# A change to a kernel

A Trainium2 kernel in raw Bass. Each change is traced through the code before it is run; then its result is given, and at the end why.

## The inputs

From the reference program:

~~~python
D_MODEL = 1024
BATCH = 1
SEQ = 1024
DEPTH = 1
ML_H = 4
ML_HD = D_MODEL // 8
ML_W = ML_H * ML_HD
ML_CONV = 4
ML_CHUNK = 64
ATT_H = 8
ATT_KV = 2
ATT_HD = 64
ATT_W = ATT_H * ATT_HD
WINDOW = 128
ATT_BLOCK = WINDOW
ROPE_THETA = 10000.0
MIX_W = ML_W + ATT_W
IN_COLS = 4 * ML_W + 2 * ML_H + ATT_W + 2 * ATT_KV * ATT_HD
D_FF = 2816
FFN_CONV = 3
N_MOD = 6
RMS_EPS = 1e-6
HEAD_DIM = 64
N_Q_HEADS = 8
N_KV_HEADS = 2
Q_PER_KV = N_Q_HEADS // N_KV_HEADS
ATTN_WIDTH = N_Q_HEADS * HEAD_DIM
KV_WIDTH = N_KV_HEADS * HEAD_DIM
ROPE_PAIRS = HEAD_DIM // 4
Q_BLOCK = 128
POOL_WINDOWS = (2, 4, 8, 16)
N_POOL_GROUPS = len(POOL_WINDOWS)
POOL_WIDTH = D_MODEL - ATTN_WIDTH
POOL_GROUP_DIM = POOL_WIDTH // N_POOL_GROUPS
MIX_WIDTH = ATTN_WIDTH + POOL_WIDTH
IN_WIDTH = ATTN_WIDTH + 2 * KV_WIDTH + POOL_WIDTH
D_FF_2 = ((8 * D_MODEL // 3 + 255) // 256) * 256
GRID_W = 64
EPS = 1e-6
_drawn_inputs = setup_inputs
def setup_inputs(seed=0):
    out = dict(first_inputs(seed))
    for name, value in second_inputs(seed + 1).items():
        if name != "x":
            out[name + "_2"] = value
    return out
def setup_inputs(seed=0):
    import zlib
    import numpy as np
    out = dict(_drawn_inputs(seed))
    spreads = {}
    factors = {'pre_mix_g': 3.751,
     'ml_conv_b': 8.0,
     'ml_i_b': 200.0,
     'ml_norm_g': 7.46,
     'attn_sinks': 8.0,
     'attn_norm_g': 4.042,
     'post_mix_g': 3.787,
     'pre_ffn_g': 2.773,
     'ffn_conv_b': 6.994,
     'post_ffn_g': 3.962,
     'norm1_g_2': 2.774,
     'q_norm_g_2': 8.0,
     'k_norm_g_2': 8.0,
     'pool_b_2': 6.442,
     'pool_scale_2': 3.127,
     'norm2_g_2': 7.709}
    for name, (base, spread) in spreads.items():
        noise = np.random.default_rng([zlib.crc32(name.encode()), seed]).standard_normal(out[name].shape)
        drawn = base * np.exp(spread * noise) if base else spread * noise
        out[name] = __import__('jax').numpy.asarray(drawn.astype(out[name].dtype))
    for name, factor in factors.items():
        out[name] = (out[name] * factor).astype(out[name].dtype)
    return out
~~~

## The kernel

This version passes the check below. Parts that the changes do not touch are left out, as marked.

~~~python
import math
from contextlib import ExitStack
import concourse.bass as bass
from concourse import mybir
F32 = mybir.dt.float32
F32R = mybir.dt.float32r
ALU = mybir.AluOpType
ACT = mybir.ActivationFunctionType
AX = mybir.AxisListType
P = 128
D = 1024
T = 1024
DK = D // P
NB = T // P
HALF = 512
FF = 2816
FT = FF // P
ML_H = 4
# ... lines 19 to 30 left out
N_FF = 3 * FT
# ... lines 32 to 49 left out
    def __init__(self, off, i=None, per=0):
        self.off, self.i, self.per = off, i, per
    def __add__(self, k):
        return At(self.off + k, self.i, self.per)
    def val(self, mul=1, add=0):
        return self.off * mul + add if self.i is None else self.i * (self.per * mul) + (self.off * mul + add)
# ... lines 56 to 68 left out
    def __init__(self, eng, sem, start):
        self.eng, self.sem, self.n, self.box = eng, sem, start[0], start
# ... lines 71 to 74 left out
    def wait(self, back=0):
# ... lines 76 to 80 left out
def block_kernel(nc, a, out):
    ctx = ExitStack()
    with ctx:
        def sb(name, shape, dt=F32):
            return ctx.enter_context(nc.sbuf_tensor(name, shape, dt))
        sems, cleared = {}, []
        def sem(name):
            if name not in sems:
                sems[name] = cleared.pop() if cleared else ctx.enter_context(nc.semaphore(name))
            return sems[name]
# ... lines 91 to 94 left out
                def _(pool):
                    for n in old:
                        pool.sem_clear(sems[n])
# ... lines 98 to 101 left out
        identF = sb("identF", [P, P])
        onesF = sb("onesF", [P, P])
# ... lines 104 to 107 left out
        selF = sb("selF", [ML_H, ML_H, P])
        small = sb("small", [P, 64])
        identR = sb("identR", [P, P], F32R)
        bandR = sb("bandR", [P, 2, 2 * P], F32R)
        gateR = sb("gateR", [P, 2, DK, 64], F32R)
# ... lines 113 to 118 stand in the diff
        gateF = sb("gateF", [P, DK, 64])
        FREE_KB = 71
        ATT_KB = 6
        with nc.sbuf_tensor("arena_lead", [P, (FREE_KB - 32 - ATT_KB) * 256], F32), \
             nc.sbuf_tensor("query_operand", [P, ATT_KB * 256], F32R) as att_r, \
             nc.sbuf_tensor("hid_hi", [P, 4, T], F32R) as hidhi, \
             nc.sbuf_tensor("hid_lo", [P, 4, T], F32R) as hidlo:
            pass
        arena = sb("arena", [P, FREE_KB * 256])
        def ar(kb, *shape):
            n = 1
            for s in shape:
                n *= s
            v = arena[:, kb * 256:kb * 256 + n]
            if len(shape) == 2:
                return v.rearrange("p (a b) -> p a b", b=shape[1])
            return v
        ps = [ctx.enter_context(nc.psum_tensor(f"ps{i}", [P, T], F32)) for i in range(4)]
        up, down = ps[0:2], ps[2:4]
        x_park = nc.dram_tensor("x_park", (P, DK, T), F32, kind="Internal").ap()
        spill = nc.dram_tensor("spill", (P, 10, T), F32, kind="Internal").ap()
# ... lines 140 to 279 left out
                    def _(pool):
                        pool_prog(pool)
            n_up[0] += n
        def par_col(name, j=0, n=1):
            return par[:, PAR[name] + j:PAR[name] + j + n]
# ... lines 285 to 318 left out
        gbias, eps, sinks_in, csig = small[:, 18:19], small[:, 19:20], small[:, 24:32], small[:, 32:40]
# ... lines 320 to 324 left out
        squares, x_sums = ar(32, DK, T), up[0][:, :]
# ... lines 326 to 478 left out
        LN_EXP, EXP = "natural_log_exp_and_others", "exp_and_others"
# ... lines 480 to 493 left out
            def sp(self, sp):
                if self.park:
                    if self.y is not None:
                        sp.wait_ge(self.x_sum, DK)
                    sp.dma_start(x_park, self.src).then_inc(self.parked, 16)
            def act_rstd(self, act, r):
                nc.scalar.activation(self.rstd[r], self.sums[r], ACT.Ln, bias=eps, scale=1.0 / D).then_inc(self.log_done, 1)
                act.wait_ge(self.log_done, r + 1)
                nc.scalar.activation(self.rstd[r], self.rstd[r], ACT.Exp, scale=-0.5).then_inc(self.rstd_done, 1)
# ... lines 503 to 524 left out
            def pe(self, pe):
                if self.rounds == 2:
                    for k in range(DK):
                        pe.wait_ge(self.sq_done, k + 1)
                        sum_squares(self.sums[1], cbuf[:, k % 2, :], k == 0, k == DK - 1).then_inc(self.sum_done, 1)
# ... lines 530 to 568 left out
        qk, vt = ar(0, DK, T), ar(32, ML_H, T)
        hml = qk[:, 0:ML_H, :]
# ... lines 571 to 575 left out
        late_rows = (6 - ADA_FIRST) * DK
# ... lines 577 to 585 stand in the diff
        tables_in, raw_copied, rotated, rope_step = (sem("rope1_" + x) for x in ("tables", "copied", "rotated", "steps"))
        gate_sum, gate_row, rows_stored = sem("gate_sum"), sem("gate_rows"), sem("gate_rows_stored")
        g_dve, g_act, g_pe = sem("gates_vector"), sem("gates_scalar"), sem("gates_turned")
        gates_out = down[1]
# ... lines 590 to 592 left out
        def chunks(row):
            return row.rearrange("h (c t) -> h c t", t=P)
# ... lines 595 to 600 left out
        with nc.Block("w_in") as block:
# ... lines 602 to 616 left out
            def _(pe):
# ... lines 618 to 636 left out
                for t in range(2, N_IN):
                    pe.wait_ge(up_free, t + 1)
                    product(pe, up[t % 2], At(t))
# ... lines 640 to 651 stand in the diff
                        if seg:
                            pe.wait_ge(late_done, seg)
                        reduce_ada(down[1], seg * DK, late_acc[seg % 2]).then_inc(late_reduced, 1)
            @block.scalar
            def _(act):
# ... lines 657 to 659 left out
                for t in range(N_IN):
# ... lines 661 to 664 left out
                    if kind == "qkv":
                        if t >= 4:
                            act.wait_ge(spilled[t % 4], 16)
                        nc.scalar.activation(c, acc, ACT.Copy).then_inc(up_free, 1)
                        act.wait_ge(up_free, t + 3)
                        act.sem_inc(raw_copied, 1)
                    elif kind == "conv":
                        if t < 10:
                            act.wait_ge(spilled[t % 4], 32 if t >= 8 else 16)
                        nc.scalar.activation(c, acc, ACT.Identity, scale=conv_w(t - 6, 3),
                                             bias=par_col("ml_conv_b", t - 6)).then_inc(tap, 1)
                        act.wait_ge(up_free, t + 3)
# ... lines 677 to 683 stand in the diff
                        act.wait_ge(conv, 8)
                        nc.scalar.activation(c, acc, ACT.Sigmoid).then_inc(up_free, 1)
# ... lines 686 to 691 left out
                    if t == 2:
                        act.wait_ge(g_dve, 4)
# ... lines 694 to 702 left out
            def _(dve):
# ... lines 704 to 747 left out
                for t in range(N_IN):
# ... lines 749 to 758 left out
                    if kind_of(t) == "conv":
                        acc, c = up[t % 2], cbuf[:, t % 4, :]
                        dve.wait_ge(tap, t - 5)
                        for d in (1, 2, 3):
                            if d > 1:
                                dve.wait_ge(conv_step, 2 * (t - 6) + d - 1)
                            nc.vector.scalar_tensor_tensor(out=c[:, d:T], in0=acc[:, 0:T - d], scalar=conv_w(t - 6, 3 - d),
                                                           in1=c[:, d:T], op0=ALU.mult, op1=ALU.add)\
                              .then_inc(up_free if d == 3 else conv_step, 1)
# ... lines 768 to 775 stand in the diff
                        if k:
# ... lines 777 to 780 left out
                    for seg in late_closed(t - 2):
                        dve.wait_ge(late_reduced, seg + 1)
                        modulate(ADA_FIRST + seg, down[1][:, seg * DK:(seg + 1) * DK]).then_inc(late_done, 1)
# ... lines 784 to 788 left out
            def _(pool):
                for t, to in ((0, 8), (1, 9), (2, 4), (3, 5), (4, 6), (5, 7)):
                    if t == 1:
                        pool.wait_ge(raw_copied, 2)
# ... lines 793 to 841 stand in the diff
                    act.wait_ge(c_turned, c + 1)
                    if c >= 2:
# ... lines 844 to 871 stand in the diff
                    if c:
                        pe.wait_ge(c_tokens, c)
                        pe.wait_ge(c_weights, c)
                    for h in range(ML_H):
                        nc.tensor.transpose(ps_k[:, h, :], qk[:, 4 + h, tok(c)], identF[:, :])
                        nc.tensor.transpose(ps_v[:, h, :], vt[:, h, tok(c)], identF[:, :])
                        mm = nc.tensor.matmul(ps_s[:, h, :], qk[:, 4 + h, tok(c)], qk[:, h, tok(c)], start=True, stop=True)
# ... lines 879 to 968 stand in the diff
            t_sq, t_ss, t_log, t_rstd, t_nrm = (sem(name + x) for x in ("_sq", "_ss", "_log", "_rstd", "_normed"))
            t_kvq = sem(name + "_kvq")
            with nc.Block(name) as block:
                @block.sync
                def _(sp):
                    sp.dma_start(cos_t, a["rope"][:, 2 * table, :]).then_inc(t_in, 16)
                    sp.dma_start(sin_t, a["rope"][:, 2 * table + 1, :]).then_inc(t_in, 16)
                    if reload:
                        sp.dma_start(kvq, spill[:, 4:10, :]).then_inc(t_kvq, 16)
# ... lines 978 to 1028 left out
                def _(dve):
                    dve.wait_ge(t_in, 32)
                    for j in range(5):
                        if head_norm:
                            rstd = cbuf[:, 2 + j % 2, :]
                            dve.wait_ge(t_rstd, j + 1)
                            nc.vector.scalar_tensor_tensor(out=kvq[:, j, :], in0=kvq[:, j, :],
                                                           scalar=qg if j < 4 else kg, in1=rstd,
                                                           op0=ALU.mult, op1=ALU.mult).then_inc(t_nrm, 1)
# ... lines 1038 to 1040 left out
                        nc.vector.tensor_tensor(cbuf[:, j % 2, :], down[j % 2][:, :], sin_t, ALU.mult).then_inc(t_sin, 1)
                        nc.vector.tensor_tensor(kvq[:, j, :], kvq[:, j, :], cos_t, ALU.mult).then_inc(t_acc, 1)
                        dve.wait_ge(t_sin, j + 1)
                        dve.wait_ge(t_acc, 2 * j + 1)
                        nc.vector.tensor_tensor(kvq[:, j, :], kvq[:, j, :], cbuf[:, j % 2, :], ALU.add).then_inc(t_acc, 1)
# ... lines 1046 to 1086 stand in the diff
            ptile = ML_H * P
            vblocks = NB + pad // P
# ... lines 1089 to 1109 left out
            S = {x: sem(f"{name}_{x}") for x in (
                "keys", "vturned", "vhi", "vlo", "q_hi", "q_split", "scores", "stat", "neg_max", "exp", "sum", "recip",
                "scaled", "turned", "p_hi", "p_lo", "pv", "out_copy", "out", "band")}
# ... lines 1113 to 1119 stand in the diff
                                                 ACT.Copy).then_inc(S["keys"], 1)
                    for c in range(NB):
                        act.wait_ge(S["vturned"], c + 1)
                        nc.scalar.activation(vall[:, c + pad // P, :, 64:128],
                                             up[c % 2][:, 0:P].rearrange("p (g d) -> p g d", g=2),
                                             ACT.Copy).then_inc(S["vhi"], 1)
# ... lines 1126 to 1144 left out
                def _(pe):
                    for c in range(NB):
                        if c >= 2:
                            pe.wait_ge(S["vlo"], c - 1)
                        nc.tensor.transpose(up[c % 2][:, 0:P], va[:, c * P:(c + 1) * P],
                                            identF[:, :]).then_inc(S["vturned"], 1)
# ... lines 1151 to 1168 left out
            def tokens(n):
                return bass.ds(n.val(P), P)
# ... lines 1171 to 1189 left out
            def gr_closed(n, e):
                if not full:
                    return gr_before(n, e)
                return group_under(n, e) if closes(e) else None
# ... lines 1194 to 1203 stand in the diff
                        tok, q = tokens(n), qsts[n.off % 2]
                        ge(act, S["scores"], unit(n, 0), -per_n)
# ... lines 1206 to 1208 left out
                        nc.scalar.activation(qhi_odd[64:128, :, :], qa[64:128, :, tok], ACT.Copy).then_inc(S["q_hi"], 1)
                    def exponentials(n, e):
# ... lines 1211 to 1217 left out
                        else:
                            for r in range(4):
                                nc.scalar.activation(prob[sl][:, r * wk:(r + 1) * wk], up[sl][:, r * wk:(r + 1) * wk],
                                                     ACT.Exp, scale=SC, bias=st[:, sl, 4 + r:5 + r],
                                                     accum_out=st[:, sl, 8 + r:9 + r])
                            nc.scalar.activation(st[:, sl, 12:16], st[:, sl, 12:16], ACT.Exp).then_inc(S["exp"], 1)
# ... lines 1224 to 1226 left out
                    def body(n, more):
                        for e in range(per_n):
                            if e == 0 and more:
# ... lines 1230 to 1237 stand in the diff
                            for h in range(2):
                                act.wait_ge(S["turned"], u.val(2, h + 1))
                                nc.scalar.activation(half_of(pths[(e // units) % 2], e, h), half_src(h),
# ... lines 1241 to 1252 stand in the diff
                        nc.scalar.activation(otmp[0:64, :], ps_o[side(gr)][64:128, :], ACT.Copy).then_inc(S["out_copy"], 1)
                    query_blocks(act, ahead, body)
                @block.gpsimd
                def _(pool):
                    def band(n):
                        ge(pool, S["pv"], At(2 * n.off, n.i, 2 * n.per), -2)
# ... lines 1259 to 1266 stand in the diff
                        for e in range(per_n):
                            u, sl = unit(n, e), e % 2
                            pool.wait_ge(S["recip"], u.val(add=1))
                            q = 1 if full else 4
                            p = prob[sl].rearrange("p (r k) -> p r k", k=T // q)
                            nc.gpsimd.tensor_tensor(p, p, st[:, sl, 16:16 + q].unsqueeze(2).to_broadcast([P, q, T // q]),
# ... lines 1273 to 1282 stand in the diff
                    def scores(n, e, first=False):
# ... lines 1284 to 1288 left out
                        acc, q = up[e % 2], qsts[n.off % 2]
# ... lines 1290 to 1341 left out
                    def body(n, more):
                        for e in range(per_n):
# ... lines 1344 to 1346 left out
                            if group_under(n, e) is not None:
                                if full:
                                    part = e % units
                                    values(group_under(n, e), 1 - e // units, unit(n, e) + (-1),
# ... lines 1351 to 1360 stand in the diff
                @block.vector
                def _(dve):
# ... lines 1363 to 1404 left out
                    def outputs(n, gr, g):
                        dve.wait_ge(S["out_copy"], gr.val(add=1))
                        for half in range(2):
                            o_ = ps_o[side(gr)][0:64, :].rearrange("p (j s t) -> p j s t", s=2, t=P)[:, :, half, :]
                            t_ = otmp[0:64, :].rearrange("p (j s t) -> p j s t", s=2, t=P)[:, :, half, :]
                            ins = nc.vector.tensor_tensor(qa[64 * half:64 * half + 64, 2 * g:2 * g + 2, tokens(n)],
                                                          o_, t_, ALU.add)
                        ins.then_inc(S["out"], 1)
# ... lines 1413 to 1417 left out
                    def body(n, more):
                        for e in range(per_n):
# ... lines 1420 to 1427 left out
                            if gr is not None and full:
                                outputs(n if e >= units else n + (-1), gr, 1 - e // units)
                            elif gr is not None:
                                outputs(n if e else n + (-1), gr, ((e - 1) // units) % 2)
# ... lines 1432 to 1438 stand in the diff
        class Mix:
            def __init__(self):
                self.squared, self.summed, self.log_done, self.rstd_done = (
                    sem("mix_" + x) for x in ("squares", "sums", "logs", "rstd"))
                self.product = sem("mix_products")
                self.op_hi, self.op_lo = sem("mix_hi"), sem("mix_lo")
            def tile(self, j):
                return hml[:, j, :] if j < 4 else qa[:, j - 4, :]
            def sp(self, sp):
                pass
# ... lines 1449 to 1465 left out
            def pe(self, pe):
                for j in range(4):
                    pe.wait_ge(self.squared, j + 1)
                    sum_squares(down[1], cbuf[:, j, :], j == 0, j == 3).then_inc(self.summed, 1)
# ... lines 1470 to 1517 left out
        def feed_forward(name, base, y, conv_gelu, lead, x_again=None, y_squares=None):
            u0 = n_up[0]
            F = {x: sem(f"{name}_{x}") for x in ("tap", "step", "conv", "act", "prod", "phi", "plo", "dsum", "dfree", "zero")}
# ... lines 1521 to 1673 left out
                            dve.sem_inc(F["prod"], 1)
# ... lines 1675 to 1679 left out
                            nc.vector.tensor_tensor(cb(p, 1), cb(p, 1), cb(p, 0), ALU.mult).then_inc(F["prod"], 1)
# ... lines 1681 to 1730 left out
                    def _(pool):
                        add_squares(pool, y_squares[0], y_squares[1])
# ... lines 1733 to 1748 left out
            def __init__(self):
                self.loaded, self.given, self.step, self.mean = (
                    sem("pool_" + x) for x in ("in", "given", "steps", "means"))
                self.product, self.biased = sem("pool_out"), sem("pool_bias")
            def sp(self, sp):
                sp.dma_start(edge_t, a["edge"]).then_inc(self.loaded, 16)
                sp.dma_start(pool_wt, a["pool_w_2"][0].rearrange("g c d -> c g d")).then_inc(self.loaded, 16)
# ... lines 1756 to 1816 left out
            def __init__(self):
                self.op_hi, self.op_lo = sem("mix2_hi"), sem("mix2_lo")
            def tile(self, j):
                return qa[:, j, :] if j < 4 else pool_u[:, j - 4, :]
            def sp(self, sp):
                pass
            def pe(self, pe):
                pass
# ... lines 1825 to 1853 left out
        o_turn, o_copy, o_out = sem("out_turned"), sem("out_copied"), sem("out_stored")
# ... lines 1855 to 1858 left out
            def _(pe):
                for b in range(NB):
                    if b >= 2:
                        pe.wait_ge(o_copy, b - 1)
                    for k in range(DK):
                        mm = nc.tensor.transpose(up[b % 2][:, k * P:(k + 1) * P], xt[:, k, b * P:(b + 1) * P], identF[:, :])
                    mm.then_inc(o_turn, 1)
            @block.scalar
            def _(act):
                for b in range(NB):
                    act.wait_ge(o_turn, b + 1)
                    nc.scalar.activation(rows[:, b, :], up[b % 2][:, :], ACT.Copy).then_inc(o_copy, 1)
            @block.sync
            def _(sp):
                for b in range(NB):
                    sp.wait_ge(o_copy, b + 1)
                    sp.dma_start(out_v[b], rows[:, b, :]).then_inc(o_out, 16)
                sp.wait_ge(o_out, 16 * NB)
# ... lines 1877 to 1888 left out
    row = ((t // 64).astype(f)[None, :] * inv[:, None]).astype(f)
    col = ((t % 64).astype(f)[None, :] * inv[:, None]).astype(f)
    two = _np.tile(_np.concatenate([row, row, col, col]), (2, 1))
# ... lines 1892 to 1912 left out
~~~

## The check

Each version is built for the chip and then run in the instruction-level simulator with its race detector on. The run must end, and the outputs must be finite and agree with the reference within bounds. A version can fail by a data race, a semaphore race, a deadlock, NaN or inf, wrong values, a read of memory that it has not written, or a refusal by the build. The simulator fills memory that was never written with NaN and refuses most reads of bytes that still belong to an earlier tile. The race detector takes semaphore waits and drains, with what follows from them, as order. Queue order serves between TensorE's matmuls and transposes, except in the row-tile case below; on another engine it does not order a compute instruction's write after an earlier compute instruction's read, whatever the distance. It also counts as data races, when nothing orders them, two engines on one PSUM bank and 32-partition quadrant, reads included; two matmuls from different row tiles of one tiling mode into one bank and quadrant; and two Pool instructions in which different Q7 cores both read or both write the same 16 partitions, the cores being counted from each operand's start partition. A wait on an engine's compute instruction covers its earlier compute instructions. Most reads of SBUF or PSUM bytes last written under another tensor's name are refused, padding included.

## Change 1, to the kernel above

~~~diff
--- before.py
+++ after.py
@@ -113,6 +113,8 @@
         raw = sb("raw", [P, RAW, D])
         whi = sb("whi", [P, RING, D], F32R)
         wlo = sb("wlo", [P, RING, D], F32R)
+        with nc.sbuf_tensor("chunk_work", [P, DK * T], F32) as chunk_work:
+            pass
         hhi = sb("hhi", [P, DK, T], F32R)
         hlo = sb("hlo", [P, DK, T], F32R)
         cbuf = sb("cbuf", [P, 4, T])
@@ -577,9 +579,11 @@
         LATE_FROM = 8
         row_z, row_i, row_a, row_w, row_m, row_c = (
             arena[0:ML_H, kb * 256:kb * 256 + T] for kb in (32, 36, 40, 44, 60, 64))
-        cols = sb("key_columns", [P, 2, NB, ML_H])
+        col_space = gateF[:, :, :].rearrange("p a b -> p (a b)")
+        cols = col_space[:, 0:P].rearrange("p (a c h) -> p a c h", a=4, h=ML_H)
+        decay = col_space[:, P:P + ML_H * NB].rearrange("p (h c) -> p h c", c=NB)
         m0 = small[0:ML_H, 44:52]
-        rows_dram = nc.dram_tensor("gate_rows", (3, ML_H, T), F32, kind="Internal").ap()
+        rows_dram = nc.dram_tensor("gate_rows", (ML_H, T), F32, kind="Internal").ap()
         KEY_SCALE = math.log(float(P) ** -0.5)
         tap, conv, conv_step = sem("ml_tap"), sem("ml_conv"), sem("ml_conv_step")
         spilled = [sem(f"spilled{i}") for i in range(4)]
@@ -640,12 +644,15 @@
                     if 2 <= t <= 6:
                         rotate(t - 2)
                     if t == 6:
-                        pe.wait_ge(g_act, 4)
-                        for i, row in enumerate((row_i, row_z)):
+                        pe.wait_ge(g_act, 5)
+                        for i, row in enumerate((row_i, row_z, row_w, row_m)):
                             for c in range(NB):
                                 at = (i * NB + c) * ML_H
-                                mm = nc.tensor.transpose(gates_out[:, at:at + ML_H], row[:, c * P:(c + 1) * P],
-                                                         identF[0:ML_H, 0:ML_H])
+                                nc.tensor.transpose(gates_out[:, at:at + ML_H], row[:, c * P:(c + 1) * P],
+                                                    identF[0:ML_H, 0:ML_H])
+                        for h in range(ML_H):
+                            mm = nc.tensor.matmul(gates_out[:, P + h * NB:P + (h + 1) * NB], selF[:, h, :],
+                                                  chunks(row_w)[:, :, P - 1], start=True, stop=True)
                         mm.then_inc(g_pe, 1)
                     for seg in late_closed(t - 1):
                         pe.wait_ge(late_added, (seg + 1) * DK)
@@ -677,7 +684,7 @@
                         nc.scalar.activation(qk[:, t - 6, :], c, ACT.Silu).then_inc(conv, 1)
                     elif kind == "v":
                         if t == 14:
-                            act.wait_ge(rows_stored, 48)
+                            act.wait_ge(rows_stored, 16)
                             act.wait_ge(g_pe, 1)
                         nc.scalar.activation(vt[:, t - 14, :], acc, ACT.Copy).then_inc(up_free, 1)
                     else:
@@ -768,8 +775,9 @@
                     if t == 7:
                         dve.wait_ge(g_pe, 1)
                         nc.vector.tensor_copy(cols[:, :, :, :].rearrange("p a c h -> p (a c h)"),
-                                              gates_out[:, 0:2 * NB * ML_H]).then_inc(g_dve, 1)
-                        dve.wait_ge(rows_stored, 48)
+                                              gates_out[:, 0:P])
+                        nc.vector.tensor_copy(decay[:, :, :].rearrange("p h c -> p (h c)"),
+                                              gates_out[:, P:P + ML_H * NB]).then_inc(g_dve, 1)
                     for m in late_at(t):
                         k, seg = m % DK, m // DK
                         dve.wait_ge(late_loaded[m % 3], 16 * (m // 3 + 1))
@@ -793,49 +801,82 @@
                     else:
                         pool.wait_ge(rope_step, 3 * ROPED.index(t) + 3)
                     pool.dma_start(spill[:, to, :], cbuf[:, t % 4, :]).then_inc(spilled[t % 4], 16)
-                pool.wait_ge(g_act, 5)
-                for r, row in enumerate((row_a, row_w, row_m)):
-                    pool.dma_start(rows_dram[r], row).then_inc(rows_stored, 16)
+                pool.wait_ge(g_dve, 8)
+                pool.dma_start(rows_dram, row_a).then_inc(rows_stored, 16)
                 for t in range(18, N_IN):
                     pool.wait_ge(up_free, t + 3)
                     pool.dma_start(spill[:, t - 18, :], cbuf[:, t % 4, :]).then_inc(spilled[t % 4], 16)
-                pool.wait_ge(rows_stored, 48)
+                pool.wait_ge(rows_stored, 16)
                 for i in range(4):
                     pool.wait_ge(spilled[i], 16 * (3 if i < 2 else 2))
         n_up[0] += N_IN
         def heads(v, width=P):
             return v.rearrange("p (h t) -> p h t", t=width)
-        queries, weights_, key_tok, value_tok, value_w, bc_a, bc_w, bc_m = ([None, None] for _ in range(8))
-        for i in range(2):
-            queries[i], weights_[i] = heads(cbuf[:, i, 0:512]), heads(cbuf[:, i, 512:1024])
-            key_tok[i] = heads(cbuf[:, 2, 512 * i:512 * i + 512])
-            value_w[i] = heads(ar(48 + 4 * i, 1024), 2 * P)
-            bc_a[i], bc_w[i], bc_m[i] = (heads(ar(56 + 6 * i + 2 * r, 512)) for r in range(3))
-        value_tok = [heads(ar(68, 512)), heads(gateF[:, :, :].rearrange("p a b -> p (a b)"))]
-        state = heads(cbuf[:, 3, :], 2 * P)
-        ps_num, ps_den, ps_s = heads(up[0][:, 0:512]), up[1][:, 0:512], heads(up[1][:, 512:1024])
-        ps_k, ps_v, ps_u = heads(down[0][:, 0:512]), heads(down[0][:, 512:1024]), down[1]
+        VA = P + 1
+        work_at = [0]
+        def work(*shape):
+            n, at = math.prod(shape), work_at[0]
+            work_at[0] += n
+            v = chunk_work[:, at:at + n]
+            return v.rearrange("p (a b) -> p a b", b=shape[1]) if len(shape) == 2 else v
+        weights_, key_tok, gate_tok = ([work(ML_H, P) for _ in range(2)] for _ in range(3))
+        value_tok, value_w, numer = ([work(ML_H, VA) for _ in range(2)] for _ in range(3))
+        state, squares_c = work(ML_H, VA), work(ML_H, P)
+        stats = [[work(ML_H) for _ in range(6)] for _ in range(2)]
+        row_bc = ar(48, ML_H, T)
+        ps_heads = [up[h // 2][:, (h % 2) * HALF:(h % 2) * HALF + 3 * VA].rearrange("p (a b) -> p a b", b=VA)
+                    for h in range(ML_H)]
+        ps_k, ps_v = heads(down[0][:, 0:512]), heads(down[0][:, 512:1024])
+        ps_s, ps_t = heads(down[1][:, 0:512]), heads(down[1][:, 512:1024])
         qa = ar(16, 4, T)
         ka, va = ar(32, T), ar(36, T)
         kvq = ar(16, 6, T)
-        rows_in = [sem("chunk_rows0"), sem("chunk_rows1")]
-        c_turned, c_tokens, c_arg, c_exp, c_query, c_weights, c_ones = (
-            sem("chunk_" + x) for x in ("turned", "tokens", "exponents", "exps", "queries", "weights", "decays"))
-        c_main, c_update, c_read, c_den, c_den_free, c_state, c_zero, c_done, kvq_in = (
-            sem("chunk_" + x) for x in ("outputs", "update", "read", "den", "den_free", "state", "zero", "done", "kvq"))
+        rows_in, gate_in, kvq_in = sem("chunk_rows"), sem("chunk_gates"), sem("chunk_kvq")
+        c_turned, c_tokens, c_arg, c_exp, c_weights, c_values, c_gain = (
+            sem("chunk_" + x) for x in ("turned", "tokens", "exponents", "exps", "weights", "values", "gains"))
+        c_inter, c_main, c_update, c_out = (sem("chunk_" + x) for x in ("inter", "outputs", "update", "out_turned"))
+        c_state, c_zero, c_num, c_den, c_sq, c_var, c_log, c_rstd, c_scaled, c_done = (
+            sem("chunk_" + x) for x in ("state", "zero", "numerators", "den", "squares", "var", "logs", "rstd", "scaled",
+                                        "done"))
         with nc.Block("ml_chunks") as block:
             def tok(c):
                 return slice(c * P, (c + 1) * P)
             @block.sync
             def _(sp):
-                for c in range(NB):
-                    if c >= 2:
-                        sp.wait_ge(c_done, c - 1)
-                    for r, v in enumerate((bc_a, bc_w, bc_m)):
-                        sp.dma_start(v[c % 2], rows_dram[r][:, tok(c)].partition_broadcast(P)).then_inc(rows_in[c % 2], 16)
+                for c in range(0, NB, 2):
+                    two = slice(c * P, (c + 2) * P)
+                    sp.dma_start(row_bc[:, :, two], rows_dram[:, two].partition_broadcast(P)).then_inc(rows_in, 16)
+                    if c == 0:
+                        for b in range(2):
+                            sp.dma_start(gate_tok[b], spill[:, 0:4, tok(b)]).then_inc(gate_in, 16)
+                for c in range(2, NB):
+                    sp.wait_ge(c_done, c - 1)
+                    sp.dma_start(gate_tok[c % 2], spill[:, 0:4, tok(c)]).then_inc(gate_in, 16)
                 sp.wait_ge(c_turned, NB)
                 sp.dma_start(kvq, spill[:, 4:10, :]).then_inc(kvq_in, 16)
                 sp.wait_ge(kvq_in, 16)
+            @block.gpsimd
+            def _(pool):
+                def values(c):
+                    pool.wait_ge(c_tokens, c + 1)
+                    if c >= 2:
+                        pool.wait_ge(c_update, c - 1)
+                    nc.gpsimd.tensor_tensor(value_w[c % 2], value_tok[c % 2],
+                                            cols[:, 1, c, :].unsqueeze(2).to_broadcast([P, ML_H, VA]),
+                                            ALU.mult).then_inc(c_values, 1)
+                def gains_of(c):
+                    pool.wait_ge(gate_in, 16 * (c + 1))
+                    nc.gpsimd.tensor_tensor(gate_tok[c % 2], gate_tok[c % 2],
+                                            par_col("ml_norm_g", 0, 4).unsqueeze(2).to_broadcast([P, ML_H, P]),
+                                            ALU.mult).then_inc(c_gain, 1)
+                nc.gpsimd.memset(value_tok[0][:, :, P:VA], 1.0)
+                nc.gpsimd.memset(value_tok[1][:, :, P:VA], 1.0).then_inc(c_zero, 1)
+                pool.wait_ge(c_zero, 2)
+                values(0)
+                gains_of(0)
+                for c in range(1, NB):
+                    values(c)
+                    gains_of(c)
             @block.scalar
             def _(act):
                 def tokens(c):
@@ -844,28 +885,36 @@
                         act.wait_ge(c_update, c - 1)
                         act.wait_ge(c_main, c - 1)
                     nc.scalar.activation(key_tok[c % 2], ps_k, ACT.Copy)
-                    nc.scalar.activation(value_tok[c % 2], ps_v, ACT.Copy)
-                    for h in range(ML_H):
-                        ins = nc.scalar.activation(value_w[c % 2][:, h, 0:P], ps_v[:, h, :], ACT.Identity,
-                                                   scale=cols[:, 1, c, h:h + 1])
-                    ins.then_inc(c_tokens, 1)
+                    nc.scalar.activation(value_tok[c % 2][:, :, 0:P], ps_v, ACT.Copy).then_inc(c_tokens, 1)
                 def exponentials(c):
                     act.wait_ge(c_arg, c + 1)
                     w = weights_[c % 2]
                     for h in range(ML_H):
                         ins = nc.scalar.activation(w[:, h, :], w[:, h, :], ACT.Exp, bias=cols[:, 0, c, h:h + 1])
                     ins.then_inc(c_exp, 1)
+                def squares_of(c):
+                    act.wait_ge(c_num, c + 1)
+                    for h in range(ML_H):
+                        ins = nc.scalar.activation(squares_c[:, h, :], numer[c % 2][:, h, 0:P], ACT.Square,
+                                                   accum_out=stats[c % 2][1][:, h:h + 1])
+                    ins.then_inc(c_sq, 1)
+                def rstd(c):
+                    v = stats[c % 2][2]
+                    act.wait_ge(c_var, 2 * c + 2)
+                    nc.scalar.activation(v, v, ACT.Ln, bias=eps, scale=1.0 / P).then_inc(c_log, 1)
+                    act.wait_ge(c_log, c + 1)
+                    nc.scalar.activation(v, v, ACT.Exp, scale=-0.5).then_inc(c_rstd, 1)
                 nc.scalar.preload_act_table_set(LN_EXP)
-                exponentials(0)
                 tokens(0)
                 tokens(1)
+                exponentials(0)
                 for c in range(NB):
                     if c + 1 < NB:
                         exponentials(c + 1)
-                    act.wait_ge(c_main, c + 1)
-                    nc.scalar.activation(hml[:, :, tok(c)], ps_num, ACT.Copy).then_inc(c_read, 1)
+                    squares_of(c)
                     if c + 2 < NB:
                         tokens(c + 2)
+                    rstd(c)
             @block.tensor
             def _(pe):
                 def turn(c):
@@ -879,90 +928,130 @@
                     mm.then_inc(c_turned, 1)
                 def update(c):
                     pe.wait_ge(c_tokens, c + 1)
-                    pe.wait_ge(c_ones, c + 1)
+                    pe.wait_ge(c_values, c + 1)
                     if c:
                         pe.wait_ge(c_state, c)
                     for h in range(ML_H):
-                        mm = nc.tensor.matmul(ps_u[:, h * 256:h * 256 + 256], key_tok[c % 2][:, h, :],
-                                              value_w[c % 2][:, h, :], start=True, stop=True)
+                        mm = nc.tensor.matmul(ps_heads[h][:, 2, :], key_tok[c % 2][:, h, :], value_w[c % 2][:, h, :],
+                                              start=True, stop=True)
                     mm.then_inc(c_update, 1)
                 def outputs(c):
+                    if c:
+                        pe.wait_ge(c_state, c)
+                        pe.wait_ge(c_num, c)
+                    else:
+                        pe.wait_ge(c_zero, 2)
+                    for h in range(ML_H):
+                        mm = nc.tensor.matmul(ps_heads[h][:, 1, :], qk[:, h, tok(c)], state[:, h, :], start=True, stop=True)
+                    mm.then_inc(c_inter, 1)
                     pe.wait_ge(c_weights, c + 1)
-                    pe.wait_ge(c_query, c + 1)
                     pe.wait_ge(c_tokens, c + 1)
+                    for h in range(ML_H):
+                        mm = nc.tensor.matmul(ps_heads[h][:, 0, :], weights_[c % 2][:, h, :], value_tok[c % 2][:, h, :],
+                                              start=True, stop=True)
+                    mm.then_inc(c_main, 1)
+                def turn_back(c):
+                    pe.wait_ge(c_scaled, c + 1)
                     if c:
-                        pe.wait_ge(c_read, c)
-                        pe.wait_ge(c_den_free, c)
-                        pe.wait_ge(c_state, c)
-                    else:
-                        pe.wait_ge(c_zero, 1)
-                    w, q = weights_[c % 2], queries[c % 2]
+                        pe.wait_ge(c_done, c)
                     for h in range(ML_H):
-                        nc.tensor.matmul(ps_num[:, h, :], value_tok[c % 2][:, h, :], w[:, h, :], start=True, stop=False)
-                        nc.tensor.matmul(ps_num[:, h, :], state[:, h, 0:P], q[:, h, :], start=False, stop=True)
-                    nc.tensor.matmul(ps_den, onesF[:, :], w.rearrange("p h t -> p (h t)"), start=True, stop=False,
-                                     skip_group_check=True)
-                    for h in range(ML_H):
-                        mm = nc.tensor.matmul(heads(ps_den)[:, h, :], state[:, h, P:2 * P], q[:, h, :], start=False,
-                                              stop=(h == ML_H - 1), skip_group_check=True)
-                    mm.then_inc(c_main, 1)
+                        mm = nc.tensor.transpose(ps_t[:, h, :], numer[c % 2][:, h, 0:P], identF[:, :])
+                    mm.then_inc(c_out, 1)
                 turn(0)
+                turn(1)
                 update(0)
-                turn(1)
                 for c in range(NB):
                     outputs(c)
                     if c + 2 < NB:
                         turn(c + 2)
                     if c + 1 < NB:
                         update(c + 1)
+                    if c:
+                        turn_back(c - 1)
+                turn_back(NB - 1)
             @block.vector
             def _(dve):
                 def exponents(c):
-                    dve.wait_ge(rows_in[c % 2], 48 * (c // 2 + 1))
+                    dve.wait_ge(rows_in, 16 * (c // 2 + 1))
                     if c >= 2:
                         dve.wait_ge(c_main, c - 1)
-                    nc.vector.tensor_tensor(weights_[c % 2], bc_a[c % 2],
+                    nc.vector.tensor_tensor(weights_[c % 2], row_bc[:, :, tok(c)],
                                             causal[:, :].unsqueeze(1).to_broadcast([P, ML_H, P]), ALU.add).then_inc(c_arg, 1)
-                    nc.vector.tensor_tensor(queries[c % 2], qk[:, 0:4, tok(c)], bc_w[c % 2], ALU.mult).then_inc(c_query, 1)
-                    if c >= 2:
-                        dve.wait_ge(c_update, c - 1)
-                    nc.vector.tensor_copy(value_w[c % 2][:, :, P:2 * P],
-                                          cols[:, 1, c, :].unsqueeze(2).to_broadcast([P, ML_H, P])).then_inc(c_ones, 1)
                 def weigh(c):
                     dve.wait_ge(c_exp, c + 1)
                     dve.wait_ge(c_turned, c + 1)
                     nc.vector.tensor_tensor(weights_[c % 2], weights_[c % 2], ps_s, ALU.mult).then_inc(c_weights, 1)
-                nc.vector.memset(cbuf[:, 3, :], 0.0).then_inc(c_zero, 1)
-                exponents(0)
-                exponents(1)
-                weigh(0)
-                dve.wait_ge(c_zero, 1)
-                for c in range(NB):
-                    if c + 1 < NB:
-                        weigh(c + 1)
-                    w, m = bc_w[c % 2], bc_m[c % 2]
-                    m_flat = m.rearrange("p h t -> p (h t)")
+                def new_state(c):
                     dve.wait_ge(c_update, c + 1)
-                    dve.wait_ge(c_main, c + 1)
+                    dve.wait_ge(c_inter, c + 1)
                     if c:
                         dve.wait_ge(c_state, c)
                     for h in range(ML_H):
                         ins = nc.vector.scalar_tensor_tensor(out=state[:, h, :], in0=state[:, h, :],
-                                                             scalar=w[:, h, P - 1:P],
-                                                             in1=ps_u[:, h * 256:h * 256 + 256], op0=ALU.mult,
-                                                             op1=ALU.add)
+                                                             scalar=decay[:, h, c:c + 1], in1=ps_heads[h][:, 2, :],
+                                                             op0=ALU.mult, op1=ALU.add)
                     ins.then_inc(c_state, 1)
-                    nc.vector.tensor_tensor(m_flat, ps_den, m_flat, ALU.max).then_inc(c_den, 1)
-                    dve.wait_ge(c_den, 3 * c + 1)
-                    nc.vector.scalar_tensor_tensor(out=m_flat, in0=ps_den, scalar=-1.0, in1=m_flat, op0=ALU.mult,
-                                                   op1=ALU.max).then_inc(c_den_free, 1)
-                    dve.wait_ge(c_den_free, c + 1)
-                    nc.vector.reciprocal(m_flat, m_flat).then_inc(c_den, 2)
-                    dve.wait_ge(c_den, 3 * c + 3)
-                    dve.wait_ge(c_read, c + 1)
-                    nc.vector.tensor_tensor(hml[:, :, tok(c)], hml[:, :, tok(c)], m, ALU.mult).then_inc(c_done, 1)
+                def numerators(c):
+                    n = numer[c % 2]
+                    dve.wait_ge(c_main, c + 1)
+                    if c >= 2:
+                        dve.wait_ge(c_out, c - 1)
+                    for h in range(ML_H):
+                        nc.vector.tensor_copy(n[:, h, :], ps_heads[h][:, 0, :]).then_inc(c_den, 1)
+                    for h in range(ML_H):
+                        dve.wait_ge(c_den, 7 * c + h + 1)
+                        ins = nc.vector.scalar_tensor_tensor(out=n[:, h, :], in0=ps_heads[h][:, 1, :],
+                                                             scalar=cols[:, 2, c, h:h + 1], in1=n[:, h, :],
+                                                             op0=ALU.mult, op1=ALU.add)
+                    ins.then_inc(c_num, 1)
+                def denominators(c):
+                    n, r = numer[c % 2], stats[c % 2][0]
+                    d = n[:, :, P]
+                    dve.wait_ge(c_num, c + 1)
+                    nc.vector.scalar_tensor_tensor(out=r, in0=d, scalar=-1.0, in1=d, op0=ALU.mult,
+                                                   op1=ALU.max).then_inc(c_den, 1)
+                    dve.wait_ge(c_den, 7 * c + 5)
+                    nc.vector.tensor_tensor(r, r, cols[:, 3, c, :], ALU.max).then_inc(c_den, 1)
+                    dve.wait_ge(c_den, 7 * c + 6)
+                    nc.vector.reciprocal(r, r).then_inc(c_den, 1)
+                def variance(c):
+                    r, q, v = stats[c % 2][0:3]
+                    dve.wait_ge(c_den, 7 * c + 7)
+                    dve.wait_ge(c_sq, c + 1)
+                    nc.vector.tensor_tensor(v, q, r, ALU.mult).then_inc(c_var, 1)
+                    dve.wait_ge(c_var, 2 * c + 1)
+                    nc.vector.tensor_tensor(v, v, r, ALU.mult).then_inc(c_var, 1)
+                def scale(c):
+                    n, r, v = numer[c % 2][:, :, 0:P], stats[c % 2][0], stats[c % 2][2]
+                    dve.wait_ge(c_rstd, c + 1)
+                    nc.vector.tensor_tensor(v, v, r, ALU.mult).then_inc(c_scaled_by, 1)
+                    dve.wait_ge(c_scaled_by, c + 1)
+                    nc.vector.tensor_tensor(n, n, v.unsqueeze(2).to_broadcast([P, ML_H, P]), ALU.mult)\
+                      .then_inc(c_scaled, 1)
+                def gated(c):
+                    dve.wait_ge(c_out, c + 1)
+                    dve.wait_ge(c_gain, c + 1)
+                    nc.vector.tensor_tensor(hml[:, :, tok(c)], ps_t, gate_tok[c % 2], ALU.mult).then_inc(c_done, 1)
+                c_scaled_by = sem("chunk_scale")
+                nc.vector.memset(state, 0.0).then_inc(c_zero, 1)
+                exponents(0)
+                exponents(1)
+                weigh(0)
+                for c in range(NB):
+                    if c + 1 < NB:
+                        weigh(c + 1)
+                    new_state(c)
+                    numerators(c)
+                    denominators(c)
+                    if c:
+                        scale(c - 1)
                     if c + 2 < NB:
                         exponents(c + 2)
+                    variance(c)
+                    if c:
+                        gated(c - 1)
+                scale(NB - 1)
+                gated(NB - 1)
         cos_t, sin_t = ar(40, T), ar(44, T)
         def rope_stage(name, table, rot, reload, head_norm, also=None):
             t_in, t_rot, t_sin, t_acc = sem(name + "_in"), sem(name + "_rotated"), sem(name + "_sin"), sem(name + "_sum")
@@ -1046,41 +1135,7 @@
         gflat = gateR[:, :, :, :].rearrange("p i a b -> p (i a b)")
         qhi_odd = att_r[:, 1024:1536].rearrange("p (j t) -> p j t", t=P)
         hflat, lflat = hhi[:, :, :].rearrange("p k t -> p (k t)"), hlo[:, :, :].rearrange("p k t -> p (k t)")
-        class Heads:
-            def __init__(self):
-                self.gates_in, self.squared, self.summed, self.log_done, self.rstd_done, self.normed, self.gated = (
-                    sem("heads_" + x) for x in ("gates_in", "squares", "sums", "logs", "rstd", "normed", "gated"))
-                self.turn = sem("heads_turn")
-                self.gates = ar(48, ML_H, T)
-                self.sq, self.rstd = heads(cbuf[:, 3, 0:512]), heads(cbuf[:, 3, 512:1024])
-                self.acc = down[1][:, 512:1024]
-            def tok(self, n):
-                return bass.ds(n.val(P), P)
-            def sp(self, sp):
-                sp.dma_start(self.gates, spill[:, 0:4, :]).then_inc(self.gates_in, 16)
-            def act_square(self, act, n):
-                nc.scalar.activation(self.sq, hml[:, :, self.tok(n)], ACT.Square).then_inc(self.squared, 1)
-            def act_rstd(self, act, n):
-                act.wait_ge(self.summed, n.val(add=1))
-                if n.off > 0 or n.i is not None:
-                    act.wait_ge(self.gated, n.val())
-                nc.scalar.activation(self.rstd, heads(self.acc), ACT.Ln, bias=eps, scale=1.0 / P).then_inc(self.log_done, 1)
-                act.wait_ge(self.log_done, n.val(add=1))
-                nc.scalar.activation(self.rstd, self.rstd, ACT.Exp, scale=-0.5).then_inc(self.rstd_done, 1)
-            def pe(self, pe, n):
-                pe.wait_ge(self.squared, n.val(add=1))
-                nc.tensor.matmul(self.acc, onesF[:, :], cbuf[:, 3, 0:512], start=True, stop=True).then_inc(self.summed, 1)
-            def pool(self, pool, n):
-                h, gate = hml[:, :, self.tok(n)], self.gates[:, :, self.tok(n)]
-                gain = par_col("ml_norm_g", 0, 4).unsqueeze(2).to_broadcast([P, ML_H, P])
-                nc.gpsimd.tensor_tensor(gate, gate, gain, ALU.mult)
-                pool.wait_ge(self.rstd_done, n.val(add=1))
-                pool.sem_inc(self.turn, 1)
-                nc.gpsimd.tensor_tensor(h, h, self.rstd, ALU.mult).then_inc(self.normed, 1)
-                pool.wait_ge(self.normed, n.val(add=1))
-                pool.sem_inc(self.turn, 1)
-                nc.gpsimd.tensor_tensor(h, h, gate, ALU.mult).then_inc(self.gated, 1)
-        def attention(name, full, also=None):
+        def attention(name, full):
             pad = 0 if full else P
             nkc = NB if full else 2
             wk = nkc * P
@@ -1113,7 +1168,7 @@
             with nc.Block(name + "_keys") as block:
                 @block.scalar
                 def _(act):
-                    nc.scalar.preload_act_table_set(LN_EXP if also else EXP)
+                    nc.scalar.preload_act_table_set(EXP if full else LN_EXP)
                     for g in range(2):
                         for r in range(2):
                             nc.scalar.activation(khh[64 * r:64 * r + 64, g, pad:kn], ka[64 * g:64 * g + 64, :],
@@ -1194,10 +1249,6 @@
             def side(gr):
                 return (gr.off % 2) if full else 0
             with nc.Block(name) as block:
-                if also:
-                    @block.sync
-                    def _(sp):
-                        also.sp(sp)
                 @block.scalar
                 def _(act):
                     def stage_queries(n):
@@ -1230,8 +1281,6 @@
                                 stage_queries(n + 1)
                             if e + 1 < per_n or more:
                                 exponentials(n, e + 1)
-                            if also and e == 1 and (n.off > 0 or n.i is not None):
-                                also.act_rstd(act, n + (-1))
                             u, gr = unit(n, e), group(n, e)
                             if e % units == 0:
                                 ge(act, S["pv"], gr, -1)
@@ -1241,12 +1290,8 @@
                                                      ACT.Copy).then_inc(S["p_hi"], 1)
                             if gr_closed(n, e) is not None:
                                 copy_out(gr_closed(n, e))
-                        if also:
-                            also.act_square(act, n)
                         if not more:
                             copy_out(group(n, per_n - 1))
-                            if also:
-                                also.act_rstd(act, n)
                     def copy_out(gr):
                         act.wait_ge(S["pv"], gr.val(add=1))
                         ge(act, S["out"], gr)
@@ -1259,8 +1304,6 @@
                         nc.gpsimd.tensor_copy(vband[n.off % 2],
                                               lflat[:, bass.ds(n.val(384), 768)]).then_inc(S["band"], 1)
                     def ahead():
-                        if also:
-                            pool.wait_ge(also.gates_in, 16)
                         if not full:
                             band(At(0))
                     def body(n, more):
@@ -1273,10 +1316,6 @@
                                                     ALU.mult).then_inc(S["scaled"], 1)
                         if not full and more:
                             band(n + 1)
-                        if also and (n.off > 0 or n.i is not None):
-                            also.pool(pool, n + (-1))
-                        if also and not more:
-                            also.pool(pool, n)
                     query_blocks(pool, ahead, body)
                 @block.tensor
                 def _(pe):
@@ -1351,10 +1390,6 @@
                                            range(2 * part, 2 * part + 2))
                                 else:
                                     values(gr_before(n, e), ((e - 1) // units) % 2, unit(n, e) + (-1))
-                            if also and e == 0 and (n.off > 0 or n.i is not None):
-                                also.pe(pe, n + (-1))
-                        if also and not more:
-                            also.pe(pe, n)
                         if not more:
                             values(group(n, per_n - 1), 1, unit(n, per_n - 1))
                     query_blocks(pe, ahead, body)
@@ -1432,7 +1467,7 @@
                         if not more:
                             outputs(n, group(n, per_n - 1), 1)
                     query_blocks(dve, ahead, body)
-        attention("attn", False, Heads())
+        attention("attn", False)
         lasting = ("weights_loaded0", "weights_loaded1", "weights_hi", "weights_lo", "tiles_multiplied", "up_free",
                    "dve_step", "spilled0", "spilled1", "spilled2", "spilled3", "gate_rows_stored")
         recycle("clear_mixers", lasting)
~~~

### Trace

1. The diff in order.
 - `chunk_work` is allocated and released, so `hhi` lies over it.
 - `cols` moves into `gateF` with four kinds; `decay` is added there; `rows_dram` shrinks to one row set.
 - PE at t == 6 waits `g_act` 5, transposes four rows and adds four `selF` matmuls into `down[1]`.
 - The ACT wait on `rows_stored` becomes 16; DVE makes two copies at t == 7.
 - Pool waits `g_dve` 8 and stores only `row_a`.
 - New chunk buffers come from `work(...)`, and `ps_heads` puts three 129-column regions in each bank of `up`.
 - The sync, Pool, ACT, PE and DVE programs of `ml_chunks` are rewritten with new semaphores.
 - `Heads` and every `also` hook leave `attention`.

2. Does `chunk_work` hold its pieces? Three pairs of 512 make 3072, three pairs of 516 make 3096, state is 516, squares 512, stats 48. The sum is 7244 of 8192 floats. The span is 32 KiB, the size of `hhi`, so total space does not grow. Each piece needs a write under this name before a read: weights by `exponents`, keys and values by ACT, column 128 of the values by the Pool memsets, `value_w` by Pool's `values`, `numer` by DVE's `numerators`, the stats by DVE and by ACT's `accum_out`, gates by DMA, state by memset; the squares are written by ACT and not read. Those writers are all present.

3. Are the gate transposes in range? `at` ends at 31*4 + 4 = 128, and the decays occupy 128 to 160, all in bank 0 of `down[1]`. A selector [4,128] against [4,8] gives [128,8]. `start=True` clears written bits, not data, as the Trainium skill's PSUM page states, so the transposed columns survive. `cols` has 4*8*4 = 128 columns and `decay` 32 of `gateF`'s 512. DVE copies after `g_pe`; later reductions into `down[1]` follow `late_added`, which DVE gives after that copy.

4. Can `g_dve` reach 8? The increments before t == 7 are in left-out lines. The printed lines neither contradict nor confirm that the last copy is the eighth; this stays open. If it is, Pool stores `row_a` after it, and ACT's wait for 16 at t == 14 is met.

5. Is the algebra preserved? Weights [s,t] against values [s,129] give [t,129]; state [d,129] read through q gives the inter term, scaled by `cols[:, 2, c, h:h + 1]`, which is w at that token. Column 128 holds the denominator. `denominators` forms max(|d|, m) and its reciprocal, `variance` multiplies the sum of squares by r twice, and `scale` applies rstd times r. The transpose back returns [d,t], where the gate and gain apply. The values agree with the old form.

6. Counts: `c_den` gets four copies plus three per chunk, so 7c + 7 closes. `c_var` gets two per chunk. `c_zero` reaches 2 only with both memsets, one from DVE and one from Pool, so a wait for 2 covers both. `rows_in` gets 16 per pair of chunks, on one queue in flight together; chunk 0 waits for 16 while up to four DMAs share the semaphore. The DMA page warns that such a partial wait can be met by later DMAs' increments. `gate_in` shares one semaphore over the first two loads in the same way. This is a possible semaphore fault.

7. The new PSUM layout. `ps_heads[h]` starts at `up[h // 2][:, (h % 2) * HALF`, and 3*129 = 387 floats fit in one 512-float bank. Thus main (0), inter (1) and update (2) of a head share one bank and all four quadrants. Can PE write one region while DVE reads another?

8. Chunk 0. PE runs `update(0)`, then in `outputs(0)` the inter matmuls, `.then_inc(c_inter, 1)`, then waits `c_weights` 1 and `c_tokens` 1 and issues main. DVE runs `weigh(0)`, `weigh(1)`, then `new_state(0)`, which waits only `c_update` 1 and `c_inter` 1 and reads `ps_heads[h][:, 2, :]`. `c_weights` 1 came from `weigh(0)`, well before. Once inter ends, main writes region 0 while DVE reads region 2 of the same bank. Does something indirect order main(0)? `weigh(1)` waits `c_exp` 2 and `c_turned` 2; the second turn precedes `outputs(0)`. `exponentials(1)` waits only `c_arg` 2, from `exponents(1)`, which for c < 2 waits for no main. Nothing makes `new_state(0)` follow main(0), nor main(0) follow `c_state` 1.

9. A middle chunk, c = 4. Main(4) waits `c_weights` 5 and `c_tokens` 5. `new_state(4)` waits `c_update` 5, `c_inter` 5 and `c_state` 4. Preceding it, `weigh(5)` needs `exponentials(5)`, which rests on `exponents(5)` after `c_main` 4, that is main(3). ACT's `tokens(5)` also waits `c_main` 4. No path includes main(4). At c = 7 `weigh` is skipped, and the pair is equally open. The deleted DVE line `dve.wait_ge(c_main, c + 1)` stood before the state update and now stands only in `numerators`, after it.

10. The neighbour on the other side: `update(c + 1)` waits `c_tokens`, `c_values` and `c_state` c + 1, then writes region 2. DVE increments `c_state` and goes straight to `numerators(c)`, which reads regions 0 and 1. PE does not wait for `c_num` until `outputs(c + 1)`. So `update(1)` can write a head's bank while `numerators(0)` reads it, a second open pair.

11. The remaining banks: `turn(c)` waits `c_tokens` c and `c_weights` c, so reads of `ps_k`, `ps_v` and `ps_s` are over before reuse. `ps_t` sits in the second bank of `down[1]`, apart from `ps_s`; `turn_back` waits `c_done`. These close. Removing `Heads` takes its waits and its accesses together, and `hml` is complete at the block's end.

12. Weighing: the PSUM page says a different address in the same bank and quadrant still collides, and the check counts two engines there without order. Step 8's pair arises in the first chunk and step 10's right after. The shared DMA semaphores of step 6 are a lesser possibility, and `g_dve` is unseen. The forecast is a PSUM bank race between PE's main matmuls and DVE's state update.

Verdict before the run: it fails with a data race (chance of passing: 4 in 100).

### Result

The version failed with a semaphore race.

~~~text
SemaphoreRace: DVE (I-2884) waits for semaphore $160 chunk_rows >= 16, which can be met by SP (I-2356) (incremented it to 16) and also by SP (I-2361) (incremented it to 64): on hardware the wait may pass after either.
~~~

## Trying a fix

Step 6 found this: DVE's `exponents` wait for `chunk_rows` 16 can be met by SP's first row load, I-2356, and also by I-2361. `gate_in` has the same slip. Each load must wait for its predecessor's full count; this needs no new semaphore.

~~~diff
--- before.py
+++ after.py
@@ -846,10 +846,15 @@
                 for c in range(0, NB, 2):
                     two = slice(c * P, (c + 2) * P)
+                    if c:
+                        sp.wait_ge(rows_in, 16 * (c // 2))
                     sp.dma_start(row_bc[:, :, two], rows_dram[:, two].partition_broadcast(P)).then_inc(rows_in, 16)
                     if c == 0:
                         for b in range(2):
+                            if b:
+                                sp.wait_ge(gate_in, 16)
                             sp.dma_start(gate_tok[b], spill[:, 0:4, tok(b)]).then_inc(gate_in, 16)
                 for c in range(2, NB):
                     sp.wait_ge(c_done, c - 1)
+                    sp.wait_ge(gate_in, 16 * c)
                     sp.dma_start(gate_tok[c % 2], spill[:, 0:4, tok(c)]).then_inc(gate_in, 16)
                 sp.wait_ge(c_turned, NB)
@@ -907,6 +912,6 @@
                 nc.scalar.preload_act_table_set(LN_EXP)
                 tokens(0)
+                exponentials(0)
                 tokens(1)
-                exponentials(0)
                 for c in range(NB):
                     if c + 1 < NB:
@@ -932,4 +937,5 @@
                     if c:
                         pe.wait_ge(c_state, c)
+                        pe.wait_ge(c_num, c)
                     for h in range(ML_H):
                         mm = nc.tensor.matmul(ps_heads[h][:, 2, :], key_tok[c % 2][:, h, :], value_w[c % 2][:, h, :],
@@ -984,5 +990,5 @@
                 def new_state(c):
                     dve.wait_ge(c_update, c + 1)
-                    dve.wait_ge(c_inter, c + 1)
+                    dve.wait_ge(c_main, c + 1)
                     if c:
                         dve.wait_ge(c_state, c)
~~~

Serial loads close both counts. Three hidden faults are mended too: `new_state` now waits for main, `update` waits for `c_num`, closing steps 8 and 10, and `exponentials(0)` precedes `tokens(1)`. Otherwise `turn(1)` waits for `c_weights` 1, hence for that exponential, while `tokens(1)` waits for `turn(1)`: a deadlock. The new waits rest on earlier work and form no cycle. The left-out `g_dve` and `g_act` counts and attention's padding remain the risk. Chance of passing: 77 in 100.

The patched version passed the check.

The pass shows that the patched version meets the check; it was not run on a chip. The serial loads cure the shared counts, but give up the overlap of the row loads and of successive gate loads. "Each load must wait for its predecessor's full count" is too strong: a semaphore for each load in flight would also serve. The ordering hunks were not tested alone. `c_inter` is now incremented without a wait.

## Why change 1 failed

A wait for a count proves that a particular load has landed only if the count cannot be reached before that load lands. An increment that the wait does not count is safe when it is ordered after the wait, or after the increments that the wait counts. The later row loads were ordered after neither. The starting kernel also shared semaphores, but waited for all 48 of a chunk's three loads on `rows_in[c % 2]`, and `sp.wait_ge(c_done, c - 1)` held back that semaphore's next loads. The DMA page of the Trainium skill reports the hazard on trn2; on a chip this wait could pass before its rows have landed.

The trace in hindsight. Step 6 found the cause. Step 12 then set it down as "a lesser possibility" and chose the PSUM race, although all four row loads are issued without a wait between them.

Order would have shown which fault comes first. The first main matmuls wait for `c_weights` 1, which rests on `weigh(0)`, `c_exp`, `c_arg` and so on the `rows_in` wait in `exponents(0)`.

Step 8 also takes `c_weights` 1 as given, "well before". In the failing code `turn(1)` waits for it, while `exponentials(0)`, which it needs, stands behind `tokens(1)`, which needs `turn(1)`. The old order had `exponentials(0)` first. The trace missed this cycle, which stops PE before the PSUM pairs of steps 8 and 10 are reached. Step 12's statement that step 8's pair "arises in the first chunk" is therefore false of this version.

Those pairs stand open in the code once the cycle is gone. The patched version mends the cycle and both pairs, but no run reported any of them. The space sum of step 2 and the counts of `c_den` and `c_var` recount correctly.

To carry over. When loads are changed to run ahead, count how many DMAs can be in flight on each semaphore: a wait for less than their full total proves no particular load has landed. Then rank suspected faults by which wait the dependency chain reaches first.
